# Expert pipeline fully unrolled in Python, with a four-deep ring for gathered token rows

A Trainium2 kernel in raw Bass, reviewed for correctness before it was run.

## The reference

~~~python
import jax, jax.numpy as jnp
from jax import lax
import numpy as np
D_MODEL = 1024
BATCH = 1
SEQ = 1024
DEPTH = 1
N_ATT_HEADS = 8
ATT_HEAD_DIM = 128
KV_LORA = 256
IDX_HEADS = 8
IDX_DIM = 64
TOPK_MAX = 256
Q_BLOCK = 128
N_RET_HEADS = 4
RET_QK_DIM = 128
RET_V_DIM = 256
RET_CHUNK = 128
N_GROUPS = 4
EXPERTS_PER_GROUP = 4
N_EXPERTS = N_GROUPS * EXPERTS_PER_GROUP
EXPERT_FF = 256
TOP_K_EXPERTS = 2
EPS = 1e-6
ATT_Q_W = N_ATT_HEADS * ATT_HEAD_DIM
RET_QK_W = N_RET_HEADS * RET_QK_DIM
RET_V_W = N_RET_HEADS * RET_V_DIM
SPLITS = (ATT_Q_W, KV_LORA, IDX_HEADS * IDX_DIM, IDX_DIM, IDX_HEADS,
          RET_QK_W, RET_QK_W, RET_V_W, RET_V_W, D_MODEL, D_MODEL)
IN_WIDTH = sum(SPLITS)
kernel_name = "hybrid_dsa_retention_hmoe_block"
def rms_norm(x, g):
    xf = x.astype(jnp.float32)
    y = xf * lax.rsqrt(jnp.mean(xf * xf, axis=-1, keepdims=True) + EPS)
    return (y * g.astype(jnp.float32)).astype(x.dtype)
def group_norm_heads(x, g):
    xf = x.astype(jnp.float32)
    mu = jnp.mean(xf, axis=-1, keepdims=True)
    var = jnp.mean(jnp.square(xf - mu), axis=-1, keepdims=True)
    return ((xf - mu) * lax.rsqrt(var + EPS) * g.astype(jnp.float32)).astype(x.dtype)
def alibi_slopes(n_heads):
    return 2.0 ** (-8.0 * jnp.arange(1, n_heads + 1, dtype=jnp.float32) / n_heads)
def retention_decays(n_heads):
    return 1.0 - 2.0 ** (-5.0 - jnp.arange(n_heads, dtype=jnp.float32))
def sparse_indexed_attention(q, k, v, q_idx, k_idx, w_idx, slopes):
    B, S, H, Dh = q.shape
    n_sel = min(TOPK_MAX, S // 4)
    nb = S // Q_BLOCK
    key_pos = jnp.arange(S)
    k_idx32 = k_idx.astype(jnp.float32)
    def to_blocks(a):
        return a.reshape((B, nb, Q_BLOCK) + a.shape[2:]).swapaxes(0, 1)
    def one_block(args):
        qb, qib, wb, blk = args
        q_pos = blk * Q_BLOCK + jnp.arange(Q_BLOCK)
        causal = key_pos[None, :] <= q_pos[:, None]
        dots = jnp.einsum('bqhd,bsd->bqhs', qib.astype(jnp.float32), k_idx32) * (IDX_DIM ** -0.5)
        score = jnp.einsum('bqhs,bqh->bqs', jax.nn.relu(dots), wb.astype(jnp.float32))
        score = jnp.where(causal[None], score, -jnp.inf)
        _, sel = lax.top_k(score, n_sel)
        k_sel = jax.vmap(lambda kk, ii: kk[ii])(k, sel)
        v_sel = jax.vmap(lambda vv, ii: vv[ii])(v, sel)
        logits = jnp.einsum('bqhd,bqkd->bhqk', qb, k_sel).astype(jnp.float32) * (Dh ** -0.5)
        dist = (q_pos[None, :, None] - sel).astype(jnp.float32)
        logits = logits - slopes[None, :, None, None] * dist[:, None]
        valid = sel <= q_pos[None, :, None]
        logits = jnp.where(valid[:, None], logits, -jnp.inf)
        p = jax.nn.softmax(logits, axis=-1).astype(v.dtype)
        return jnp.einsum('bhqk,bqkd->bqhd', p, v_sel)
    out = lax.map(one_block, (to_blocks(q), to_blocks(q_idx), to_blocks(w_idx), jnp.arange(nb)))
    return out.swapaxes(0, 1).reshape(B, S, H, Dh)
def retention_chunkwise(q, k, v, gammas):
    B, S, H, Dk = q.shape
    Dv = v.shape[-1]
    C = RET_CHUNK
    n = S // C
    log_g = jnp.log(gammas)
    i = jnp.arange(C, dtype=jnp.float32)
    rel = i[:, None] - i[None, :]
    decay_intra = jnp.where(rel[None] >= 0, jnp.exp(rel[None] * log_g[:, None, None]), 0.0)
    q_decay = jnp.exp((i + 1.0)[None] * log_g[:, None])
    k_decay = jnp.exp((C - 1.0 - i)[None] * log_g[:, None])
    chunk_decay = jnp.exp(C * log_g)
    def chunks(a):
        return a.astype(jnp.float32).reshape(B, n, C, H, a.shape[-1]).transpose(1, 0, 3, 2, 4)
    qc = chunks(q)
    kc = chunks(k) * (Dk ** -0.5)
    vc = chunks(v)
    def step(state, xs):
        qi, ki, vi = xs
        intra = jnp.einsum('bhqd,bhkd->bhqk', qi, ki) * decay_intra[None]
        o = (jnp.einsum('bhqk,bhkv->bhqv', intra, vi)
             + jnp.einsum('bhqd,bhdv->bhqv', qi * q_decay[None, :, :, None], state))
        state = (chunk_decay[None, :, None, None] * state
                 + jnp.einsum('bhkd,bhkv->bhdv', ki * k_decay[None, :, :, None], vi))
        return state, o
    init = jnp.zeros((B, H, Dk, Dv), jnp.float32)
    _, o = lax.scan(step, init, (qc, kc, vc))
    return o.transpose(1, 0, 3, 2, 4).reshape(B, S, H, Dv)
def hierarchical_moe(h, w_group, b_group, w_er, b_er, w_gate, w_up, w_down):
    B, S, D = h.shape
    t = h.reshape(B * S, D)
    g_logits = (t @ w_group).astype(jnp.float32) + b_group.astype(jnp.float32)
    g_prob = jax.nn.softmax(g_logits, axis=-1)
    g_sel = jnp.argmax(g_logits, axis=-1)
    g_w = jnp.take_along_axis(g_prob, g_sel[:, None], axis=1)
    e_logits = ((t @ w_er).astype(jnp.float32) + b_er.astype(jnp.float32)).reshape(-1, N_GROUPS, EXPERTS_PER_GROUP)
    e_in = jnp.take_along_axis(e_logits, g_sel[:, None, None], axis=1)[:, 0]
    top_v, top_i = lax.top_k(e_in, TOP_K_EXPERTS)
    top_p = jax.nn.softmax(top_v, axis=-1) * g_w
    expert_id = g_sel[:, None] * EXPERTS_PER_GROUP + top_i
    comb = jnp.sum(jax.nn.one_hot(expert_id, N_EXPERTS, dtype=jnp.float32) * top_p[..., None], axis=1)
    hg = jnp.einsum('td,edf->tef', t, w_gate)
    hu = jnp.einsum('td,edf->tef', t, w_up)
    act = jax.nn.silu(hg) * hu * comb[..., None].astype(hg.dtype)
    out = jnp.einsum('tef,efd->td', act, w_down)
    return out.reshape(B, S, D).astype(h.dtype)
def setup_inputs(seed: int = 0) -> dict:
    key = jax.random.key(seed)
    ks = jax.random.split(key, 24)
    L = DEPTH
    f32 = jnp.float32
    def nrm(k, shape, fan_in):
        return jax.random.normal(k, shape, f32) * (fan_in ** -0.5)
    def gain(k, shape):
        return 1.0 + 0.02 * jax.random.normal(k, shape, f32)
    return {
        "x": jax.random.normal(ks[0], (BATCH, SEQ, D_MODEL), f32),
        "norm1_g": gain(ks[1], (L, D_MODEL)),
        "w_in": nrm(ks[2], (L, D_MODEL, IN_WIDTH), D_MODEL),
        "kv_norm_g": gain(ks[3], (L, KV_LORA)),
        "w_kv_up": nrm(ks[4], (L, KV_LORA, 2 * ATT_HEAD_DIM), KV_LORA),
        "q_norm_g": gain(ks[5], (L, ATT_HEAD_DIM)),
        "k_norm_g": gain(ks[6], (L, ATT_HEAD_DIM)),
        "idx_k_norm_g": gain(ks[7], (L, IDX_DIM)),
        "ret_norm_g": gain(ks[8], (L, N_RET_HEADS, RET_V_DIM)),
        "w_att_branch": nrm(ks[9], (L, ATT_Q_W, D_MODEL), ATT_Q_W),
        "w_ret_branch": nrm(ks[10], (L, RET_V_W, D_MODEL), RET_V_W),
        "w_out": nrm(ks[11], (L, D_MODEL, D_MODEL), D_MODEL),
        "norm2_g": gain(ks[12], (L, D_MODEL)),
        "w_group_router": nrm(ks[13], (L, D_MODEL, N_GROUPS), D_MODEL),
        "b_group_router": 0.01 * jax.random.normal(ks[14], (L, N_GROUPS), f32),
        "w_expert_router": nrm(ks[15], (L, D_MODEL, N_EXPERTS), D_MODEL),
        "b_expert_router": 0.01 * jax.random.normal(ks[16], (L, N_EXPERTS), f32),
        "w_exp_gate": nrm(ks[17], (L, N_EXPERTS, D_MODEL, EXPERT_FF), D_MODEL),
        "w_exp_up": nrm(ks[18], (L, N_EXPERTS, D_MODEL, EXPERT_FF), D_MODEL),
        "w_exp_down": nrm(ks[19], (L, N_EXPERTS, EXPERT_FF, D_MODEL), EXPERT_FF),
    }
def reference(x, norm1_g, w_in, kv_norm_g, w_kv_up, q_norm_g, k_norm_g, idx_k_norm_g,
              ret_norm_g, w_att_branch, w_ret_branch, w_out, norm2_g, w_group_router,
              b_group_router, w_expert_router, b_expert_router, w_exp_gate, w_exp_up,
              w_exp_down):
    B, S, D = x.shape
    slopes = alibi_slopes(N_ATT_HEADS)
    gammas = retention_decays(N_RET_HEADS)
    points = np.cumsum(np.array(SPLITS))[:-1].tolist()
    h = x
    for l in range(DEPTH):
        n = rms_norm(h, norm1_g[l])
        proj = n @ w_in[l]
        (q_att, c_kv, q_idx, k_idx, w_idx, r_q, r_k, r_v, r_gate,
         g_att, g_ret) = jnp.split(proj, points, axis=-1)
        q = rms_norm(q_att.reshape(B, S, N_ATT_HEADS, ATT_HEAD_DIM), q_norm_g[l])
        kv = rms_norm(c_kv, kv_norm_g[l]) @ w_kv_up[l]
        k_sh, v_sh = jnp.split(kv, 2, axis=-1)
        k_sh = rms_norm(k_sh, k_norm_g[l])
        k_idx = rms_norm(k_idx, idx_k_norm_g[l])
        w_idx = w_idx * (IDX_HEADS ** -0.5)
        att = sparse_indexed_attention(q, k_sh, v_sh,
                                       q_idx.reshape(B, S, IDX_HEADS, IDX_DIM),
                                       k_idx, w_idx, slopes)
        y_att = att.reshape(B, S, ATT_Q_W) @ w_att_branch[l]
        ret = retention_chunkwise(r_q.reshape(B, S, N_RET_HEADS, RET_QK_DIM),
                                  r_k.reshape(B, S, N_RET_HEADS, RET_QK_DIM),
                                  r_v.reshape(B, S, N_RET_HEADS, RET_V_DIM), gammas)
        ret = group_norm_heads(ret, ret_norm_g[l]).astype(h.dtype)
        y_ret = (jax.nn.silu(r_gate) * ret.reshape(B, S, RET_V_W)) @ w_ret_branch[l]
        mixed = jax.nn.sigmoid(g_att) * y_att + jax.nn.sigmoid(g_ret) * y_ret
        h = h + mixed @ w_out[l]
        n2 = rms_norm(h, norm2_g[l])
        h = h + hierarchical_moe(n2, w_group_router[l], b_group_router[l],
                                 w_expert_router[l], b_expert_router[l],
                                 w_exp_gate[l], w_exp_up[l], w_exp_down[l])
    return h
_drawn_inputs = setup_inputs
def setup_inputs(seed=0):
    import zlib
    import numpy as np
    out = dict(_drawn_inputs(seed))
    spreads = {}
    factors = {'kv_norm_g': 4.135,
     'q_norm_g': 4.737,
     'k_norm_g': 7.95,
     'ret_norm_g': 21.436,
     'b_group_router': 15.638,
     'b_expert_router': 45.068,
     'norm2_g': 6.763}
    for name, (base, spread) in spreads.items():
        noise = np.random.default_rng([zlib.crc32(name.encode()), seed]).standard_normal(out[name].shape)
        drawn = base * np.exp(spread * noise) if base else spread * noise
        out[name] = __import__('jax').numpy.asarray(drawn.astype(out[name].dtype))
    for name, factor in factors.items():
        out[name] = (out[name] * factor).astype(out[name].dtype)
    return out
~~~

## The kernel before

This version passed the check below.

Parts that the change does not touch are left out, as marked.

~~~python
from contextlib import ExitStack
import numpy as np
import concourse.bass as bass
from concourse import mybir
ALU = mybir.AluOpType
ACT = mybir.ActivationFunctionType
F32 = mybir.dt.float32
F32R = mybir.dt.float32r
I32 = mybir.dt.int32
U32 = mybir.dt.uint32
X = mybir.AxisListType.X
P = 128
S = 1024
D = 1024
NT = S // P
KT = D // P
HA, DH = 8, 128
KVL = 256
HI, DI = 8, 64
TOPK = 256
HR, DK, DV = 4, 128, 256
NG, EPG, NE, FF = 4, 4, 16, 256
EPS = 1e-6
BIG = 1e30
TAKEN = -3e38
BANK = 512
C_Q = 0
C_KV = C_Q + HA * DH
C_QI = C_KV + KVL
C_KI = C_QI + HI * DI
C_RQ = C_KI + DI + HI
C_RK = C_RQ + HR * DK
C_RV = C_RK + HR * DK
C_RG = C_RV + HR * DV
C_GA = C_RG + HR * DV
C_GR = C_GA + D
KVW = KVL + DI + HI
K_ID = 0
K_REL = K_ID + P
K_CAUS = K_REL + S
K_RM = K_CAUS + P
K_QD = K_RM + HR * P
K_KD = K_QD + HR
K_TRI = K_KD + HR
K_THR = K_TRI + P
K_EXC = K_THR + NE * NT
K_P16 = K_EXC + NE * NE
K_P4 = K_P16 + NE
K_TI = K_P4 + NG
NTILE = S * 2 // P + NE - 1
LOOP_FROM, LOOP_TO = 4, NTILE // 2 * 2 - 2
K_SI = K_TI + 32
K_TOK = K_SI + HA
K_IO = K_TOK + 2 * NT
K_END = K_IO + P
NGAIN = 21
GAMMA = [1.0 - 2.0 ** (-5.0 - h) for h in range(HR)]
GC = [g ** P for g in GAMMA]
def constants():
    c = np.zeros((P, K_END), np.float64)
    p = np.arange(P)[:, None]
    i = np.arange(P)[None, :]
    c[:, K_ID:K_ID + P] = p == i
    c[:, K_REL:K_REL + S] = np.arange(S)[None, :] - p
    c[:, K_CAUS:K_CAUS + P] = np.where(i <= p, 0.0, -BIG)
    for h, g in enumerate(GAMMA):
# ... lines 67 to 70 left out
    c[:, K_THR:K_THR + NE * NT] = np.tile(np.arange(NT) * float(P), NE)[None, :]
    e = np.arange(NE)
    c[:, K_EXC:K_EXC + NE * NE] = (e[None, :] < e[:, None]).astype(np.float64).reshape(1, -1)
    c[:, K_P16:K_P16 + NE] = NE - e
    c[:, K_P4:K_P4 + NG] = NG - np.arange(NG)
    c[:, K_TI:K_TI + 32] = np.arange(32)
    c[:, K_SI:K_SI + HA] = 2.0 ** (np.arange(HA) + 1.0)
    c[:, K_TOK:K_TOK + 2 * NT] = np.tile(np.arange(NT) * float(P), 2)[None, :] + p
    c[:, K_IO:K_IO + P] = i
    return c.astype(np.float32)
class Banks:
    def __init__(self, full, free):
        self.full, self.free = full, free
        self.count = [0] * 8
        self.released = [None] * 8
        self.at = {}
    def use(self, name, bank, n=1):
        before = sorted({self.released[b] for b in range(bank, bank + n)} - {None})
        self.count[bank] += 1
        for b in range(bank, bank + n):
            self.released[b] = (bank, self.count[bank])
        self.at[name] = (bank, self.count[bank], before)
    def col(self, name):
        return self.at[name][0] * BANK
    def wait_free(self, eng, name):
        for b, n in self.at[name][2]:
            eng.wait_ge(self.free[b], n)
    def wait_full(self, eng, name):
        eng.wait_ge(self.full[self.at[name][0]], self.at[name][1])
    def wait_read(self, eng, name):
        eng.wait_ge(self.free[self.at[name][0]], self.at[name][1])
    def filled(self, inst, name):
        inst.then_inc(self.full[self.at[name][0]], 1)
    def read(self, inst, name):
        inst.then_inc(self.free[self.at[name][0]], 1)
class Seq:
    def __init__(self, eng, sem):
        self.eng, self.sem, self.n = eng, sem, 0
    def mark(self, inst):
        self.n += 1
        inst.then_inc(self.sem, 1)
    def wait(self):
        self.eng.wait_ge(self.sem, self.n)
    def __call__(self, inst):
        self.mark(inst)
        self.wait()
class Step:
    def __init__(self, half, parity):
        self.half, self.parity = half, parity
        self.n = half * 2 + parity
    def __add__(self, d):
        s = self.parity + d
        return Step(self.half + s // 2, s % 2)
    def __sub__(self, d):
        return self + -d
    def reached(self, n):
        return self.n >= n if isinstance(self.half, int) else n <= LOOP_FROM - 2
def each_step(eng, work, last):
    for i in range(LOOP_FROM):
        work(Step(i // 2, i % 2))
    with eng.Fori(LOOP_FROM // 2, LOOP_TO // 2) as half:
        work(Step(half, 0))
        work(Step(half, 1))
    for i in range(LOOP_TO, last + 1):
        work(Step(i // 2, i % 2))
def program(nc, w, scratch, out):
    ctx = ExitStack()
    with ctx:
        def sem(name):
            return ctx.enter_context(nc.semaphore(name))
        base = (nc.sbuf_base + 63) // 64 * 64
        place = [base]
        def sb(name, shape, dt=F32, at=None):
            n = 4 * int(np.prod(shape[1:]))
            off = place[0] if at is None else at
            if at is None:
                place[0] += (n + 31) // 32 * 32
            assert off + n <= nc.sbuf_usable_end, (name, off + n, nc.sbuf_usable_end)
            return nc.alloc_sbuf_tensor_at(name, shape, dt, offset=off)
        cst = sb("cst", [P, K_END])
        gains = sb("gains", [P, 64])
        small = sb("small", [P, 512])
        slot = sb("slot", [P, 2, NT], U32)
        owner = sb("owner", [P, 32], I32)
        fresh = sb("fresh", [P, 32], I32)
        token = sb("token", [P, 32], U32)
        rows_now = sb("rows_now", [P, 2], U32)
        nt_at = place[0]
        n_hi = sb("n_hi", [P, KT, S], F32R)
        n_lo = sb("n_lo", [P, KT, S], F32R)
        NR, NH = 4, 4
        wr_at = place[0]
        w_raw = [sb(f"w_raw{i}", [P, BANK]) for i in range(NR)]
        w_hi = [sb(f"w_hi{i}", [P, BANK], F32R) for i in range(NH)]
        w_lo = [sb(f"w_lo{i}", [P, BANK], F32R) for i in range(NH)]
        dist_at = place[0]
# ... lines 167 to 174 left out
        ps = ctx.enter_context(nc.psum_tensor("ps", [P, 8 * BANK], F32))
# ... lines 176 to 207 left out
        qT_lo = [[sb(f"qT_lo{2 * i + g}", [P, 4, P], F32R, at=at) for g, at in enumerate(pair)] for i, pair in enumerate(
            [(wr_at + 4 * BANK * (NR - 1), wr_at + 4 * BANK * (NR + NH - 1)),
             (wr_at + 4 * BANK * (NR + 2 * NH - 1), r1 + 4 * 18432)])]
        prob = [r1t(f"prob{i}", [P, S], 4096 + i * S) for i in range(4)]
        pT = r1t("pT", [P, NT, 2, 4 * P], 8192)
# ... lines 213 to 223 left out
        lgt = r1t("lgt", [P, NT, NG + NE], 17592)
        n2T = sb("n2T", [P, NT, D], at=nt_at)
        n2sq = sb("n2sq", [P, D], at=dist_at + 4 * 2048)
        rs = sb("rs", [P, 16, NT * NE], at=dist_at)
        o_pre = sb("o_pre", [P, (NT + 1) * NE], at=dist_at + 16 * 4 * NT * NE)
        ones = sb("ones", [P, P], at=dist_at + 4 * 4240)
        tile_tok = sb("tile_tok", [P, 2 * NT, 32], F32R, at=dist_at + 4 * 4 * NT * NE)
        hot = sb("hot", [P, 2 * NT, P], F32R, at=dist_at + 4 * (16 * NT * NE + (NT + 1) * NE))
        W3 = 3 * 4 * BANK
        e_raw = [sb(f"e_raw{i}", [P, W3], at=nt_at + i * 4 * W3) for i in range(2)]
        e_x = [sb(f"e_x{i}", [P, D], at=nt_at + 8 * W3 + i * 4 * D) for i in range(2)]
        e_y = [sb(f"e_y{i}", [P, D], at=nt_at + 8 * W3 + 8 * D + i * 4 * D) for i in range(2)]
        e_hi = [sb(f"e_hi{i}", [P, W3], F32R, at=wr_at + i * 4 * W3) for i in range(2)]
        e_lo = [sb(f"e_lo{i}", [P, W3], F32R, at=wr_at + (2 + i) * 4 * W3) for i in range(2)]
        e_at = wr_at + 16 * W3
        x_hi = [sb(f"x_hi{i}", [P, KT, P], F32R, at=e_at + i * 4 * D) for i in range(2)]
        x_lo = [sb(f"x_lo{i}", [P, KT, P], F32R, at=e_at + (2 + i) * 4 * D) for i in range(2)]
        gated = sb("gated", [P, FF], at=e_at + 16 * D)
        arow = sb("arow", [P, FF], at=e_at + 16 * D + 4 * FF)
        at_hi = sb("at_hi", [P, 2, P], F32R, at=e_at + 16 * D + 8 * FF)
        at_lo = sb("at_lo", [P, 2, P], F32R, at=e_at + 16 * D + 12 * FF)
        t_h = [sb(f"t_h{t}", [P, D], at=nt_at + 4 * W3 + t * 4 * D) if t < 6 else r1t(f"t_h{t}", [P, D], 15424 + (t - 6) * D)
               for t in range(NT)]
        t_y = [[sb(f"t_y{i}{j}", [P, D], at=nt_at + (2 * i + j) * 4 * D) for j in range(2)] for i in range(3)]
        ident = cst[:, K_ID:K_ID + P]
        G1, GKV, GK, GKI, GRT, GQ = 0, 8, 10, 11, 12, 20
        S_QR = 432
        q_dram, att_dram, ret_dram, h_dram = scratch["q"], scratch["att"], scratch["ret"], scratch["h"]
        n2_dram, y_dram = scratch["n2"], scratch["y"]
        const_in, up_in = sem("const_in"), sem("up_in")
        x_in = [sem(f"x_in{t}") for t in range(NT)]
# ... lines 255 to 268 left out
        mx_done, ex_done, p_done = sem("mx_done"), sem("ex_done"), sem("p_done")
        att_stored = [sem(f"att_stored{i}") for i in range(2)]
        a_in = [sem(f"a_in{i}") for i in range(2)]
        a_hi_ready, a_lo_ready = sem("a_hi_ready"), sem("a_lo_ready")
        mixed, mix_hi, mix_lo = sem("mixed"), sem("mix_hi"), sem("mix_lo")
        xres_in, h_stored = [sem(f"xres_in{t}") for t in range(NT)], sem("h_stored")
        rt_in, h_half_sq, h_sq, h_rstd, n2_done, n2_stored = (sem(n) for n in ("rt_in", "h_half_sq", "h_sq", "h_rstd", "n2_done", "n2_stored"))
        g_shift, g_exp, e_shift, e_exp = (sem(n) for n in ("g_shift", "g_exp", "e_shift", "e_exp"))
        chosen, ranked, owner_done = sem("chosen"), sem("ranked"), sem("owner_done")
        hot_done, token_done, rows_placed = sem("hot_done"), sem("token_done"), sem("rows_placed")
        ew_in = [[sem(f"ew_in{i}{j}") for j in range(3)] for i in range(2)]
        ex_in = [sem(f"ex_in{i}") for i in range(2)]
        ehi_done, elo_done = [sem(f"ehi_done{j}") for j in range(3)], [sem(f"elo_done{j}") for j in range(3)]
        exT_full, exT_hi, exT_lo = sem("exT_full"), sem("exT_hi"), sem("exT_lo")
        gu_full, gu_silu, gu_read = sem("gu_full"), sem("gu_silu"), sem("gu_read")
        eaT_full, eaT_hi, eaT_lo = sem("eaT_full"), sem("eaT_hi"), sem("eaT_lo")
        ey_full, ey_read, ey_out = sem("ey_full"), sem("ey_read"), [sem(f"ey_out{i}") for i in range(2)]
        ty_in, th_in = [sem(f"ty_in{i}") for i in range(3)], sem("th_in")
        t_half, t_sum, t_out = sem("t_half"), sem("t_sum"), sem("t_out")
        def cols(src, c0, n, at=0):
            return (src, c0, n, at)
# ... lines 290 to 356 left out
        STEPS = NT * HA
        def q_turned_at(m):
            return (m // HA + 1, m % HA // 2 - 1) if m % HA in (3, 5) and m // HA + 1 < NT else None
        RET_ROUND = 23
# ... lines 361 to 385 left out
        B_XT, B_GU, B_AT, B_Y = 0, 2 * BANK, 3 * BANK, 4 * BANK
# ... lines 387 to 389 left out
        def used(c):
# ... lines 391 to 394 left out
            return chunk_used, i * (KT - 1) + k + 1
        def tile_at(i):
            return i.half + i.parity * ((NTILE + 1) // 2)
        def tile_off(t):
# ... lines 399 to 401 left out
        def _(sp):
# ... lines 403 to 444 left out
            for n, (name, k) in enumerate(act_chunks):
                load_chunk(number["ba0"] * KT + n)
                if n >= 2:
                    sp.wait_ge(a_lo_ready, n - 1)
                src = att_dram if name[:2] == "ba" else ret_dram
                sp.dma_start(a_raw[n % 2][:], src[k * P:(k + 1) * P, :]).then_inc(a_in[n % 2], 16)
            for c in range(number["wo0"] * KT, len(chunks)):
# ... lines 452 to 460 left out
            sp.dma_start(b_rt[:], w["b_rt"].unsqueeze(1)).then_inc(rt_in, 16)
            for t in range(NT):
                bk.wait_read(sp, ("wo1", t))
                sp.dma_start(h_dram[t * P:(t + 1) * P, :], h_sb[:, t, :]).then_inc(h_stored, 16)
                sp.wait_ge(n2_done, t + 1)
                sp.dma_start(n2_dram[t * P:(t + 1) * P, :], xres[:, t, :]).then_inc(n2_stored, 16)
            sp.wait_ge(owner_done, 1)
            def load_expert(i):
                n = tile_at(i)
                e = sp.value_load(owner[0:1, bass.ds(n, 1)], min_val=0, max_val=NE - 1)
                b = i.parity
                new = {"cond": sp.value_load(fresh[0:1, bass.ds(n, 1)], min_val=0, max_val=1)} if i.reached(2) else {}
                for j in range(2):
                    if i.reached(2):
                        sp.wait_ge(elo_done[j], i.n - 1)
                    for at, src in ((0, w["w_gate"]), (FF, w["w_up"])):
                        rows = src[bass.ds(e * D, D), :].rearrange("(p k) f -> p (k f)", p=P)[:, j * 1024:(j + 1) * 1024]
                        sp.dma_start(e_raw[b][:, j * 2048 + at * 4:j * 2048 + at * 4 + 1024], rows, **new).then_inc(ew_in[b][j], 16)
                    if not i.reached(2) and i.n == 1 and j == 0:
                        sp.wait_ge(ex_in[0], 16)
                if i.reached(2):
                    sp.wait_ge(elo_done[2], i.n - 1)
                rows = w["w_down"][bass.ds(e * FF, FF), :].rearrange("(p k) n -> p (k n)", p=P)
                sp.dma_start(e_raw[b][:, 4096:], rows, **new).then_inc(ew_in[b][2], 16)
            each_step(sp, load_expert, NTILE - 1)
            sp.wait_ge(h_stored, 16 * NT)
            for j in range(3):
                sp.wait_ge(elo_done[j], NTILE - 1)
            for t in range(NT):
                sp.dma_start(t_h[t][:], h_dram[t * P:(t + 1) * P, :]).then_inc(th_in, 16)
            for t in range(NT):
                sp.wait_ge(t_sum, t + 1)
                sp.dma_start(out[t * P:(t + 1) * P, :], t_h[t][:]).then_inc(t_out, 16)
            sp.wait_ge(t_out, 16 * NT)
        @block.tensor
        def _(pe):
            mm, tr = nc.tensor.matmul, nc.tensor.transpose
            def three(out, a, b, first, last, skip=False):
                mm(out, a[0], b[0], start=first, stop=False, skip_group_check=skip)
# ... lines 500 to 705 left out
            for t in range(NT):
                pe.wait_ge(n2_done, t + 1)
                bk.wait_free(pe, ("n2T", t))
                for k in range(KT):
                    last = tr(ps[:, bk.col(("n2T", t)) + k * P:bk.col(("n2T", t)) + (k + 1) * P], xres[:, t, k * P:(k + 1) * P], ident)
                bk.filled(last, ("n2T", t))
                if t >= 4:
# ... lines 713 to 715 left out
            for t in range(NT):
                if t % 4 == 0:
                    bk.wait_read(pe, ("rt", t // 4))
                last = tr(bank(("lgt",))[:, t * (NG + NE):(t + 1) * (NG + NE)], lgT[:, t * P:(t + 1) * P], ident[0:NG + NE, 0:NG + NE])
            bk.filled(last, ("lgt",))
            pe.wait_ge(chosen, 1)
# ... lines 722 to 724 left out
            bk.filled(mm(bank(name, NT * NE), cst[:, K_TRI:K_TRI + P], rs[:, 7, :], start=False, stop=True, skip_group_check=True), name)
            pe.wait_ge(hot_done, 1)
            name = ("token",)
            bk.wait_free(pe, name)
            for n in range(2 * NT):
                last = mm(bank(name, 32), hot[:, n, :], tile_tok[:, n, :],
                          start=n == 0, stop=n == 2 * NT - 1)
            bk.filled(last, name)
            def turn_rows(i):
                pe.wait_ge(ex_in[i.parity], 16 * (i.half + 1))
                if i.reached(1):
                    pe.wait_ge(exT_lo, i.n)
                for k in range(KT):
                    last = tr(ps[:, B_XT + k * P:B_XT + (k + 1) * P], e_x[i.parity][:].rearrange("s (p k) -> s k p", k=KT)[:, k, :], ident)
                last.then_inc(exT_full, 1)
            def gate_up(i):
                b = i.parity
                pe.wait_ge(exT_lo, i.n + 1)
                if i.reached(1):
                    pe.wait_ge(gu_read, i.n)
                for k in range(KT):
                    if k % 4 == 0:
                        pe.wait_ge(elo_done[k // 4], i.n + 1)
                    wk = [e[b][:, k // 4 * 2048:(k // 4 + 1) * 2048].rearrange("p (a k f) -> p k a f", a=2, f=FF)[:, k % 4]
                          for e in (e_hi, e_lo)]
                    last = three(ps[:, B_GU:B_GU + 2 * FF].rearrange("p (a f) -> p a f", a=2),
                                 (x_hi[b][:, k, :], x_lo[b][:, k, :]), wk, k == 0, k == KT - 1)
                last.then_inc(gu_full, 1)
            def turn_act(i):
# ... lines 754 to 756 left out
                for k in range(2):
                    last = tr(ps[:, B_AT + k * P:B_AT + (k + 1) * P], arow[:].rearrange("s (p k) -> s k p", k=2)[:, k, :], ident)
                last.then_inc(eaT_full, 1)
            def down(i):
                b = i.parity
                pe.wait_ge(eaT_lo, i.n + 1)
                pe.wait_ge(elo_done[2], i.n + 1)
                if i.reached(1):
                    pe.wait_ge(ey_read, i.n)
                for n in range(2):
                    for k in range(2):
                        ws = slice(4096 + k * D + n * BANK, 4096 + k * D + (n + 1) * BANK)
                        last = three(ps[:, B_Y + n * BANK:B_Y + (n + 1) * BANK], (at_hi[:, k, :], at_lo[:, k, :]),
                                     (e_hi[b][:, ws], e_lo[b][:, ws]), k == 0, k == 1)
                last.then_inc(ey_full, 1)
            turn_rows(Step(0, 0))
            def work(i):
                if i.reached(1):
                    turn_act(i - 1)
                if not (i + 1).reached(NTILE):
                    turn_rows(i + 1)
                if not i.reached(NTILE):
                    gate_up(i)
                if i.reached(1):
                    down(i - 1)
            each_step(pe, work, NTILE)
        @block.scalar
        def _(act):
            seq = Seq(act, s_act)
            A = nc.scalar.activation
            def hi(c):
                if c >= len(chunks):
                    return
                i, k = chunks[c]
                width = sum(p[2] for p in blocks[i][2])
# ... lines 792 to 880 left out
            def out_q(b):
# ... lines 882 to 889 left out
                for t in range(2 * b, NT):
                    bk.wait_read(act, (f"q{b}", t))
                    act.dma_start(q_dram[t * P:(t + 1) * P, b * BANK:(b + 1) * BANK], places[t]).then_inc(q1_stored if b else q0_stored, 16)
            def square_q0():
                for t in range(NT):
# ... lines 895 to 1036 left out
            for t in range(NT):
# ... lines 1038 to 1040 left out
                if t >= 1:
                    name = ("n2T", t - 1)
                    bk.wait_full(act, name)
                    bk.read(nc.scalar.copy(n2T[:, t - 1, :], ps[:, bk.col(name):bk.col(name) + D]), name)
            name = ("n2T", NT - 1)
            bk.wait_full(act, name)
            bk.read(nc.scalar.copy(n2T[:, NT - 1, :], ps[:, bk.col(name):bk.col(name) + D]), name)
            for g in range(2):
                name = ("rt", g)
# ... lines 1050 to 1054 left out
            A(rs[:, 8, 0:NT], rs[:, 8, 0:NT], ACT.Exp).then_inc(e_exp, 1)
            def w_part(i, j):
                b = i.parity
                act.wait_ge(ew_in[b][j], (32, 32, 16)[j] * (i.half + 1))
                if i.reached(2):
                    act.wait_ge(ey_full if j == 2 else gu_full, i.n - 1)
                ws = slice(j * 2048, (j + 1) * 2048)
                nc.scalar.copy(e_hi[b][:, ws], e_raw[b][:, ws]).then_inc(ehi_done[j], 1)
            def x_part(i):
                act.wait_ge(exT_full, i.n + 1)
                if i.reached(2):
                    act.wait_ge(gu_full, i.n - 1)
                nc.scalar.copy(x_hi[i.parity][:].rearrange("p k q -> p (k q)"), ps[:, B_XT:B_XT + D]).then_inc(exT_hi, 1)
            for j in range(3):
                w_part(Step(0, 0), j)
            act.wait_ge(n2_stored, 16 * NT)
            act.wait_ge(h_stored, 16 * NT)
            x_part(Step(0, 0))
            def work(i):
                if i.reached(1):
                    act.wait_ge(eaT_full, i.n)
                    if i.reached(2):
                        act.wait_ge(ey_full, i.n - 1)
                    nc.scalar.copy(at_hi[:].rearrange("p k q -> p (k q)"), ps[:, B_AT:B_AT + FF]).then_inc(eaT_hi, 1)
                if not (i + 1).reached(NTILE):
                    x_part(i + 1)
                    w_part(i + 1, 0)
                    w_part(i + 1, 1)
                act.wait_ge(gu_full, i.n + 1)
                if i.reached(1):
                    act.wait_ge(gu_read, i.n)
                A(gated[:], ps[:, B_GU:B_GU + FF], ACT.Silu).then_inc(gu_silu, 1)
                if not (i + 1).reached(NTILE):
                    w_part(i + 1, 2)
            each_step(act, work, NTILE - 1)
            act.wait_ge(eaT_full, NTILE)
            act.wait_ge(ey_full, NTILE - 1)
            nc.scalar.copy(at_hi[:].rearrange("p k q -> p (k q)"), ps[:, B_AT:B_AT + FF]).then_inc(eaT_hi, 1)
        @block.vector
        def _(dve):
            seq = Seq(dve, s_dve)
            V = nc.vector
            def turned_lo(half):
                for k in range(KT):
# ... lines 1099 to 1103 left out
            for pair in range(NT // 2):
                dve.wait_ge(rstd1, pair + 1)
                for t in range(2 * pair, 2 * pair + 2):
                    V.tensor_scalar(xin[:, t, :], xin[:, t, :], small[:, 8 + t:9 + t], None, ALU.mult).then_inc(xn_done, 1)
            dve.wait_ge(const_in, 16 * 2)
            seq(V.scalar_tensor_tensor(gains[:, GK:GK + 1], gains[:, GQ:GQ + 1], DH ** -0.5, gains[:, GK:GK + 1], ALU.mult, ALU.mult))
            V.tensor_scalar(gains[:, GKI:GKI + 1], gains[:, GKI:GKI + 1], DI ** -0.5, None, ALU.mult).then_inc(gains_done, 1)
            turned_lo(0)
            turned_lo(1)
# ... lines 1113 to 1139 left out
            for t in range(2, NT):
                nk = (t + 1) * P
                sc = dist[:, tile_off(t):tile_off(t) + nk]
                for h in range(HI):
# ... lines 1144 to 1148 left out
                    if h == 0:
                        V.tensor_scalar(sc, relu[n % 2][:, :nk], wv, None, ALU.mult).then_inc(relu_used, 1)
                    else:
                        V.scalar_tensor_tensor(sc, relu[n % 2][:, :nk], wv, sc, ALU.mult, ALU.add).then_inc(relu_used, 1)
# ... lines 1153 to 1220 left out
            for m in range(STEPS + 1):
                if m < STEPS:
# ... lines 1223 to 1234 left out
                    bk.wait_read(dve, name)
                    V.tensor_scalar(small[:, 128 + h:129 + h], small[:, 160 + h:161 + h], -(2.0 ** -(h + 1)), None, ALU.mult).then_inc(mx_done, 1)
                if m >= 1:
                    t, h = divmod(m - 1, HA)
                    nk = (t + 1) * P
                    dve.wait_ge(ex_done, m)
                    seq(V.reciprocal(small[:, 152 + h % 2:153 + h % 2], small[:, 144 + h:145 + h]))
                    V.tensor_scalar(prob[h % 4][:, :nk], prob[h % 4][:, :nk], small[:, 152 + h % 2:153 + h % 2], None, ALU.mult).then_inc(p_done, 1)
                    dve.wait_ge(p_done, m)
                if q_turned_at(m - 1):
# ... lines 1245 to 1329 left out
            for t in range(NT):
                inst = V.tensor_tensor(o_pre[:, (t + 1) * NE:(t + 2) * NE], o_pre[:, t * NE:(t + 1) * NE], r3(7)[:, t, :], ALU.add)
                seq(inst) if t < NT - 1 else inst.then_inc(chosen, 1)
            bk.wait_full(dve, ("rank",))
            c = bk.col(("rank",))
# ... lines 1335 to 1349 left out
            seq(V.tensor_copy(owner[:], small[:, 384:416]))
            V.tensor_tensor(fresh[:, 1:32], small[:, 385:416], small[:, 384:415], ALU.not_equal).then_inc(owner_done, 1)
            seq(V.tensor_scalar(small[:, 352:368], small[:, 352:368], float(P), None, ALU.mult))
            V.tensor_tensor(r3(5), ps[:, c:c + NT * NE].rearrange("p (t e) -> p t e", e=NE),
# ... lines 1354 to 1359 left out
            NS = 2 * NT
# ... lines 1361 to 1371 left out
            seq(V.tensor_tensor(tile_hot[:, :, 0:31], at_least[:, :, 0:31], at_least[:, :, 1:32], ALU.subtract))
            V.tensor_tensor(tile_tok[:], tile_hot, cst[:, K_TOK:K_TOK + NS].unsqueeze(2).to_broadcast([P, NS, 32]), ALU.mult).then_inc(hot_done, 1)
            bk.wait_full(dve, ("token",))
            V.tensor_copy(token[:], bank(("token",), 32)).then_inc(token_done, 1)
            dve.wait_ge(g_exp, 1)
            seq(V.tensor_reduce(r(12, NT), g_prob, X, ALU.add))
            seq(V.reciprocal(r(12, NT), r(12, NT)))
            dve.wait_ge(e_exp, 1)
            seq(V.tensor_scalar(r(13, NT), r(8, NT), 1.0, None, ALU.add))
            seq(V.reciprocal(r(13, NT), r(13, NT)))
            p1, p2 = small[:, 304:312], small[:, 312:320]
            seq(V.tensor_tensor(p1, r(12, NT), r(13, NT), ALU.mult))
            seq(V.tensor_tensor(p2, p1, r(8, NT), ALU.mult))
            def w_part(i, j):
                b = i.parity
                dve.wait_ge(ehi_done[j], i.n + 1)
                ws = slice(j * 2048, (j + 1) * 2048)
                V.tensor_tensor(e_lo[b][:, ws], e_raw[b][:, ws], e_hi[b][:, ws].bitcast(F32), ALU.subtract).then_inc(elo_done[j], 1)
            def x_part(i):
                dve.wait_ge(exT_hi, i.n + 1)
                V.tensor_tensor(x_lo[i.parity][:].rearrange("p k q -> p (k q)"), ps[:, B_XT:B_XT + D],
                                x_hi[i.parity][:].rearrange("p k q -> p (k q)").bitcast(F32), ALU.subtract).then_inc(exT_lo, 1)
            def a_part2(i):
                dve.wait_ge(eaT_hi, i.n + 1)
                V.tensor_tensor(at_lo[:].rearrange("p k q -> p (k q)"), ps[:, B_AT:B_AT + FF],
                                at_hi[:].rearrange("p k q -> p (k q)").bitcast(F32), ALU.subtract).then_inc(eaT_lo, 1)
            def rows_out(i):
                dve.wait_ge(ey_full, i.n + 1)
                if i.reached(2):
                    dve.wait_ge(ey_out[i.parity], 16 * i.half)
                V.tensor_copy(e_y[i.parity][:], ps[:, B_Y:B_Y + D]).then_inc(ey_read, 1)
            dve.wait_ge(n2_stored, 16 * NT)
            dve.wait_ge(h_stored, 16 * NT)
            w_part(Step(0, 0), 0)
            w_part(Step(0, 0), 2)
            x_part(Step(0, 0))
            def work(i):
                if i.reached(1):
                    a_part2(i - 1)
                if not (i + 1).reached(NTILE):
                    x_part(i + 1)
                    w_part(i + 1, 0)
                dve.wait_ge(gu_silu, i.n + 1)
                if i.reached(1):
                    dve.wait_ge(eaT_full, i.n)
                V.tensor_tensor(arow[:], gated[:], ps[:, B_GU + FF:B_GU + 2 * FF], ALU.mult).then_inc(gu_read, 1)
                if i.reached(1):
                    rows_out(i - 1)
                if not (i + 1).reached(NTILE):
                    w_part(i + 1, 2)
            each_step(dve, work, NTILE - 1)
            a_part2(Step((NTILE - 1) // 2, 0))
            rows_out(Step((NTILE - 1) // 2, 0))
            dve.wait_ge(th_in, 16 * NT)
            for t in range(NT):
                dve.wait_ge(ty_in[t % 3], 32 * (t // 3 + 1))
                y0, y1 = (y[:] for y in t_y[t % 3])
                V.scalar_tensor_tensor(t_h[t][:], y0, small[:, 304 + t:305 + t], t_h[t][:], ALU.mult, ALU.add).then_inc(t_half, 1)
                dve.wait_ge(t_half, t + 1)
                V.scalar_tensor_tensor(t_h[t][:], y1, small[:, 312 + t:313 + t], t_h[t][:], ALU.mult, ALU.add).then_inc(t_sum, 1)
        @block.gpsimd
        def _(pool):
            seq = Seq(pool, s_pool)
            G = nc.gpsimd
            nhalf = small[:, 500:501]
            seq(G.memset(nhalf, -0.5))
            def rstd(dst, src, n, width, last=None):
                seq(G.tensor_scalar(dst, src, 1.0 / width, EPS, ALU.mult, ALU.add))
                inst = G.tensor_tensor(dst, dst, nhalf.to_broadcast([P, n]), ALU.pow)
                if last is None:
                    seq(inst)
                else:
                    inst.then_inc(*last)
            def lo(c):
# ... lines 1446 to 1518 left out
            def out_block(name):
# ... lines 1520 to 1536 left out
                if name[0] == "q":
                    out_q(int(name[1]))
            for what, m in ret_order:
                if what == "block":
# ... lines 1541 to 1547 left out
            for b in blocks[10:]:
                ahead(b[0])
            for t in range(NT):
                pool.wait_ge(h_half_sq, t + 1)
                pool.wait_ge(h_sq, t + 1)
                seq(G.tensor_tensor(small[:, 288 + t:289 + t], small[:, 280 + t:281 + t], small[:, 296 + t:297 + t], ALU.add))
                rstd(small[:, 288 + t:289 + t], small[:, 288 + t:289 + t], 1, D, (h_rstd, 1))
            def store_y(i):
                pool.wait_ge(ey_read, i.n + 1)
                pool.dma_start(y_dram[bass.ds(tile_at(i) * P, P), :], e_y[i.parity][:]).then_inc(ey_out[i.parity], 16)
            def place_tokens(i):
                if i.reached(NTILE):
                    return
                if i.reached(2):
                    pool.wait_ge(exT_full, i.n - 1)
                G.tensor_copy(rows_now[:, i.parity:i.parity + 1], token[:, bass.ds(tile_at(i), 1)]).then_inc(rows_placed, 1)
            def gather_rows(i):
                if i.reached(NTILE):
                    return
                G.indirect_dma_start(out=e_x[i.parity][:], out_offset=None, in_=n2_dram,
                                     in_offset=bass.IndirectOffsetOnAxis(ap=rows_now[:, i.parity:i.parity + 1], axis=0)).then_inc(ex_in[i.parity], 16)
            pool.wait_ge(token_done, 1)
            pool.wait_ge(n2_stored, 16 * NT)
            pool.wait_ge(h_stored, 16 * NT)
            for i in range(2):
                place_tokens(Step(0, i))
            pool.wait_ge(rows_placed, 2)
            for i in range(2):
                gather_rows(Step(0, i))
            def work(i):
                place_tokens(i + 2)
                if not i.reached(NTILE):
                    if not (i + 2).reached(NTILE):
                        pool.wait_ge(rows_placed, i.n + 3)
                    pool.wait_ge(ehi_done[1], i.n + 1)
                    G.tensor_tensor(e_lo[i.parity][:, 2048:4096], e_raw[i.parity][:, 2048:4096], e_hi[i.parity][:, 2048:4096].bitcast(F32),
                                    ALU.subtract).then_inc(elo_done[1], 1)
                gather_rows(i + 2)
                if i.reached(2):
                    store_y(i - 2)
            each_step(pool, work, NTILE)
            store_y(Step((NTILE - 1) // 2, 0))
            for i in range(2):
                pool.wait_ge(ey_out[i], 16 * ((NTILE + 1 - i) // 2))
            for j in range(3):
                pool.wait_ge(elo_done[j], NTILE)
            for t in range(NT):
                if t >= 3:
                    pool.wait_ge(t_sum, t - 2)
                for j in range(2):
                    G.indirect_dma_start(out=t_y[t % 3][j][:], out_offset=None, in_=y_dram,
                                         in_offset=bass.IndirectOffsetOnAxis(ap=slot[:, j, t:t + 1], axis=0)).then_inc(ty_in[t % 3], 16)
def kernel(**inputs):
    import concourse.bacc as bacc
    from concourse.bass_utils import run_bass_kernel_spmd as run
    nc = bacc.Bacc("TRN2", target_bir_lowering=False, num_devices=1)
    arrays, w = {}, {}
    shapes = {
        "x": ("x", (S, D)), "w_in": ("w_in", (D, C_GR + D)),
        "w_kv_up": ("w_kv_up", (KVL, 2 * DH)), "w_att": ("w_att_branch", (D, D)), "w_ret": ("w_ret_branch", (D, D)), "w_out": ("w_out", (D, D)),
        "norm2_g": ("norm2_g", (D,)),
        "w_gate": ("w_exp_gate", (NE * D, FF)), "w_up": ("w_exp_up", (NE * D, FF)), "w_down": ("w_exp_down", (NE * FF, D)),
    }
    for name, (src, shape) in shapes.items():
        arrays[f"in_{name}"] = np.ascontiguousarray(inputs[src]).reshape(shape)
    arrays["in_w_rt"] = np.concatenate([np.asarray(inputs["w_group_router"]).reshape(D, NG),
                                        np.asarray(inputs["w_expert_router"]).reshape(D, NE)], axis=1)
    arrays["in_b_rt"] = np.concatenate([np.asarray(inputs["b_group_router"]).reshape(NG),
                                        np.asarray(inputs["b_expert_router"]).reshape(NE)])
    arrays["in_cst"] = constants()
    g = {n: np.asarray(inputs[n], np.float32).reshape(-1) for n in inputs if n.endswith("_g")}
    arrays["in_gains"] = np.ascontiguousarray(np.concatenate([
        g["norm1_g"].reshape(KT, P), g["kv_norm_g"].reshape(2, P), g["k_norm_g"].reshape(1, P),
        np.tile(g["idx_k_norm_g"], 2).reshape(1, P), g["ret_norm_g"].reshape(KT, P), g["q_norm_g"].reshape(1, P)]).T)
    for name, a in arrays.items():
        w[name[3:]] = nc.dram_tensor(name, a.shape, F32, kind="ExternalInput").ap()
    out = nc.dram_tensor("out", (S, D), F32, kind="ExternalOutput").ap()
    scratch = {n: nc.dram_tensor(f"{n}_dram", (S, D), F32, kind=SCRATCH).ap() for n in ("q", "att", "ret", "h", "n2")}
    scratch["y"] = nc.dram_tensor("y_dram", (NTILE * P, D), F32, kind=SCRATCH).ap()
# ... lines 1627 to 1629 left out
SCRATCH = "Internal"
~~~

## The change

The hardware loop over the 31 expert tiles is replaced by a plain unrolled one, so `Step` carries an integer and every tile index is static. Static columns let the indirect gather read its row numbers straight from `token`, which removes the `rows_now` staging copy and its semaphore. The ring of gathered rows grows from two buffers to `NX = 4`, so gathers are issued four tiles ahead and their latency hides behind the matmuls. The two extra buffers sit directly behind the activation scratch of the expert phase.

~~~diff
--- before.py
+++ after.py
@@ -47,9 +47,9 @@
 K_P16 = K_EXC + NE * NE
 K_P4 = K_P16 + NE
 K_TI = K_P4 + NG
 NTILE = S * 2 // P + NE - 1
-LOOP_FROM, LOOP_TO = 4, NTILE // 2 * 2 - 2
+NX = 4
 K_SI = K_TI + 32
 K_TOK = K_SI + HA
 K_IO = K_TOK + 2 * NT
 K_END = K_IO + P
@@ -114,26 +114,19 @@
     def __call__(self, inst):
         self.mark(inst)
         self.wait()
 class Step:
-    def __init__(self, half, parity):
-        self.half, self.parity = half, parity
-        self.n = half * 2 + parity
+    def __init__(self, n):
+        self.n, self.half, self.parity = n, n // 2, n % 2
     def __add__(self, d):
-        s = self.parity + d
-        return Step(self.half + s // 2, s % 2)
+        return Step(self.n + d)
     def __sub__(self, d):
-        return self + -d
+        return Step(self.n - d)
     def reached(self, n):
-        return self.n >= n if isinstance(self.half, int) else n <= LOOP_FROM - 2
-def each_step(eng, work, last):
-    for i in range(LOOP_FROM):
-        work(Step(i // 2, i % 2))
-    with eng.Fori(LOOP_FROM // 2, LOOP_TO // 2) as half:
-        work(Step(half, 0))
-        work(Step(half, 1))
-    for i in range(LOOP_TO, last + 1):
-        work(Step(i // 2, i % 2))
+        return self.n >= n
+def each_step(work, last):
+    for i in range(last + 1):
+        work(Step(i))
 def program(nc, w, scratch, out):
     ctx = ExitStack()
     with ctx:
         def sem(name):
@@ -153,9 +146,8 @@
         slot = sb("slot", [P, 2, NT], U32)
         owner = sb("owner", [P, 32], I32)
         fresh = sb("fresh", [P, 32], I32)
         token = sb("token", [P, 32], U32)
-        rows_now = sb("rows_now", [P, 2], U32)
         nt_at = place[0]
         n_hi = sb("n_hi", [P, KT, S], F32R)
         n_lo = sb("n_lo", [P, KT, S], F32R)
         NR, NH = 4, 4
@@ -230,9 +222,10 @@
         tile_tok = sb("tile_tok", [P, 2 * NT, 32], F32R, at=dist_at + 4 * 4 * NT * NE)
         hot = sb("hot", [P, 2 * NT, P], F32R, at=dist_at + 4 * (16 * NT * NE + (NT + 1) * NE))
         W3 = 3 * 4 * BANK
         e_raw = [sb(f"e_raw{i}", [P, W3], at=nt_at + i * 4 * W3) for i in range(2)]
-        e_x = [sb(f"e_x{i}", [P, D], at=nt_at + 8 * W3 + i * 4 * D) for i in range(2)]
+        e_x = [sb(f"e_x{i}", [P, D], at=nt_at + 8 * W3 + i * 4 * D if i < 2 else wr_at + 16 * W3 + 16 * D + 16 * FF + (i - 2) * 4 * D)
+               for i in range(NX)]
         e_y = [sb(f"e_y{i}", [P, D], at=nt_at + 8 * W3 + 8 * D + i * 4 * D) for i in range(2)]
         e_hi = [sb(f"e_hi{i}", [P, W3], F32R, at=wr_at + i * 4 * W3) for i in range(2)]
         e_lo = [sb(f"e_lo{i}", [P, W3], F32R, at=wr_at + (2 + i) * 4 * W3) for i in range(2)]
         e_at = wr_at + 16 * W3
@@ -274,11 +267,11 @@
         xres_in, h_stored = [sem(f"xres_in{t}") for t in range(NT)], sem("h_stored")
         rt_in, h_half_sq, h_sq, h_rstd, n2_done, n2_stored = (sem(n) for n in ("rt_in", "h_half_sq", "h_sq", "h_rstd", "n2_done", "n2_stored"))
         g_shift, g_exp, e_shift, e_exp = (sem(n) for n in ("g_shift", "g_exp", "e_shift", "e_exp"))
         chosen, ranked, owner_done = sem("chosen"), sem("ranked"), sem("owner_done")
-        hot_done, token_done, rows_placed = sem("hot_done"), sem("token_done"), sem("rows_placed")
+        hot_done, token_done = sem("hot_done"), sem("token_done")
         ew_in = [[sem(f"ew_in{i}{j}") for j in range(3)] for i in range(2)]
-        ex_in = [sem(f"ex_in{i}") for i in range(2)]
+        ex_in = [sem(f"ex_in{i}") for i in range(NX)]
         ehi_done, elo_done = [sem(f"ehi_done{j}") for j in range(3)], [sem(f"elo_done{j}") for j in range(3)]
         exT_full, exT_hi, exT_lo = sem("exT_full"), sem("exT_hi"), sem("exT_lo")
         gu_full, gu_silu, gu_read = sem("gu_full"), sem("gu_silu"), sem("gu_read")
         eaT_full, eaT_hi, eaT_lo = sem("eaT_full"), sem("eaT_hi"), sem("eaT_lo")
@@ -466,11 +459,11 @@
                 sp.dma_start(n2_dram[t * P:(t + 1) * P, :], xres[:, t, :]).then_inc(n2_stored, 16)
             sp.wait_ge(owner_done, 1)
             def load_expert(i):
                 n = tile_at(i)
-                e = sp.value_load(owner[0:1, bass.ds(n, 1)], min_val=0, max_val=NE - 1)
+                e = sp.value_load(owner[0:1, n:n + 1], min_val=0, max_val=NE - 1)
                 b = i.parity
-                new = {"cond": sp.value_load(fresh[0:1, bass.ds(n, 1)], min_val=0, max_val=1)} if i.reached(2) else {}
+                new = {"cond": sp.value_load(fresh[0:1, n:n + 1], min_val=0, max_val=1)} if i.reached(2) else {}
                 for j in range(2):
                     if i.reached(2):
                         sp.wait_ge(elo_done[j], i.n - 1)
                     for at, src in ((0, w["w_gate"]), (FF, w["w_up"])):
@@ -481,9 +474,9 @@
                 if i.reached(2):
                     sp.wait_ge(elo_done[2], i.n - 1)
                 rows = w["w_down"][bass.ds(e * FF, FF), :].rearrange("(p k) n -> p (k n)", p=P)
                 sp.dma_start(e_raw[b][:, 4096:], rows, **new).then_inc(ew_in[b][2], 16)
-            each_step(sp, load_expert, NTILE - 1)
+            each_step(load_expert, NTILE - 1)
             sp.wait_ge(h_stored, 16 * NT)
             for j in range(3):
                 sp.wait_ge(elo_done[j], NTILE - 1)
             for t in range(NT):
@@ -730,13 +723,13 @@
                 last = mm(bank(name, 32), hot[:, n, :], tile_tok[:, n, :],
                           start=n == 0, stop=n == 2 * NT - 1)
             bk.filled(last, name)
             def turn_rows(i):
-                pe.wait_ge(ex_in[i.parity], 16 * (i.half + 1))
+                pe.wait_ge(ex_in[i.n % NX], 16 * (i.n // NX + 1))
                 if i.reached(1):
                     pe.wait_ge(exT_lo, i.n)
                 for k in range(KT):
-                    last = tr(ps[:, B_XT + k * P:B_XT + (k + 1) * P], e_x[i.parity][:].rearrange("s (p k) -> s k p", k=KT)[:, k, :], ident)
+                    last = tr(ps[:, B_XT + k * P:B_XT + (k + 1) * P], e_x[i.n % NX][:].rearrange("s (p k) -> s k p", k=KT)[:, k, :], ident)
                 last.then_inc(exT_full, 1)
             def gate_up(i):
                 b = i.parity
                 pe.wait_ge(exT_lo, i.n + 1)
@@ -768,9 +761,9 @@
                         ws = slice(4096 + k * D + n * BANK, 4096 + k * D + (n + 1) * BANK)
                         last = three(ps[:, B_Y + n * BANK:B_Y + (n + 1) * BANK], (at_hi[:, k, :], at_lo[:, k, :]),
                                      (e_hi[b][:, ws], e_lo[b][:, ws]), k == 0, k == 1)
                 last.then_inc(ey_full, 1)
-            turn_rows(Step(0, 0))
+            turn_rows(Step(0))
             def work(i):
                 if i.reached(1):
                     turn_act(i - 1)
                 if not (i + 1).reached(NTILE):
@@ -778,9 +771,9 @@
                 if not i.reached(NTILE):
                     gate_up(i)
                 if i.reached(1):
                     down(i - 1)
-            each_step(pe, work, NTILE)
+            each_step(work, NTILE)
         @block.scalar
         def _(act):
             seq = Seq(act, s_act)
             A = nc.scalar.activation
@@ -1065,12 +1058,12 @@
                 if i.reached(2):
                     act.wait_ge(gu_full, i.n - 1)
                 nc.scalar.copy(x_hi[i.parity][:].rearrange("p k q -> p (k q)"), ps[:, B_XT:B_XT + D]).then_inc(exT_hi, 1)
             for j in range(3):
-                w_part(Step(0, 0), j)
+                w_part(Step(0), j)
             act.wait_ge(n2_stored, 16 * NT)
             act.wait_ge(h_stored, 16 * NT)
-            x_part(Step(0, 0))
+            x_part(Step(0))
             def work(i):
                 if i.reached(1):
                     act.wait_ge(eaT_full, i.n)
                     if i.reached(2):
@@ -1085,9 +1078,9 @@
                     act.wait_ge(gu_read, i.n)
                 A(gated[:], ps[:, B_GU:B_GU + FF], ACT.Silu).then_inc(gu_silu, 1)
                 if not (i + 1).reached(NTILE):
                     w_part(i + 1, 2)
-            each_step(act, work, NTILE - 1)
+            each_step(work, NTILE - 1)
             act.wait_ge(eaT_full, NTILE)
             act.wait_ge(ey_full, NTILE - 1)
             nc.scalar.copy(at_hi[:].rearrange("p k q -> p (k q)"), ps[:, B_AT:B_AT + FF]).then_inc(eaT_hi, 1)
         @block.vector
@@ -1401,11 +1394,11 @@
                     dve.wait_ge(ey_out[i.parity], 16 * i.half)
                 V.tensor_copy(e_y[i.parity][:], ps[:, B_Y:B_Y + D]).then_inc(ey_read, 1)
             dve.wait_ge(n2_stored, 16 * NT)
             dve.wait_ge(h_stored, 16 * NT)
-            w_part(Step(0, 0), 0)
-            w_part(Step(0, 0), 2)
-            x_part(Step(0, 0))
+            w_part(Step(0), 0)
+            w_part(Step(0), 2)
+            x_part(Step(0))
             def work(i):
                 if i.reached(1):
                     a_part2(i - 1)
                 if not (i + 1).reached(NTILE):
@@ -1418,11 +1411,11 @@
                 if i.reached(1):
                     rows_out(i - 1)
                 if not (i + 1).reached(NTILE):
                     w_part(i + 1, 2)
-            each_step(dve, work, NTILE - 1)
-            a_part2(Step((NTILE - 1) // 2, 0))
-            rows_out(Step((NTILE - 1) // 2, 0))
+            each_step(work, NTILE - 1)
+            a_part2(Step(NTILE - 1))
+            rows_out(Step(NTILE - 1))
             dve.wait_ge(th_in, 16 * NT)
             for t in range(NT):
                 dve.wait_ge(ty_in[t % 3], 32 * (t // 3 + 1))
                 y0, y1 = (y[:] for y in t_y[t % 3])
@@ -1553,41 +1546,32 @@
                 seq(G.tensor_tensor(small[:, 288 + t:289 + t], small[:, 280 + t:281 + t], small[:, 296 + t:297 + t], ALU.add))
                 rstd(small[:, 288 + t:289 + t], small[:, 288 + t:289 + t], 1, D, (h_rstd, 1))
             def store_y(i):
                 pool.wait_ge(ey_read, i.n + 1)
-                pool.dma_start(y_dram[bass.ds(tile_at(i) * P, P), :], e_y[i.parity][:]).then_inc(ey_out[i.parity], 16)
-            def place_tokens(i):
-                if i.reached(NTILE):
-                    return
-                if i.reached(2):
-                    pool.wait_ge(exT_full, i.n - 1)
-                G.tensor_copy(rows_now[:, i.parity:i.parity + 1], token[:, bass.ds(tile_at(i), 1)]).then_inc(rows_placed, 1)
+                pool.dma_start(y_dram[tile_at(i) * P:(tile_at(i) + 1) * P, :], e_y[i.parity][:]).then_inc(ey_out[i.parity], 16)
             def gather_rows(i):
                 if i.reached(NTILE):
                     return
-                G.indirect_dma_start(out=e_x[i.parity][:], out_offset=None, in_=n2_dram,
-                                     in_offset=bass.IndirectOffsetOnAxis(ap=rows_now[:, i.parity:i.parity + 1], axis=0)).then_inc(ex_in[i.parity], 16)
+                if i.reached(NX):
+                    pool.wait_ge(exT_full, i.n - NX + 1)
+                n = tile_at(i)
+                G.indirect_dma_start(out=e_x[i.n % NX][:], out_offset=None, in_=n2_dram,
+                                     in_offset=bass.IndirectOffsetOnAxis(ap=token[:, n:n + 1], axis=0)).then_inc(ex_in[i.n % NX], 16)
             pool.wait_ge(token_done, 1)
             pool.wait_ge(n2_stored, 16 * NT)
             pool.wait_ge(h_stored, 16 * NT)
-            for i in range(2):
-                place_tokens(Step(0, i))
-            pool.wait_ge(rows_placed, 2)
-            for i in range(2):
-                gather_rows(Step(0, i))
+            for i in range(NX):
+                gather_rows(Step(i))
             def work(i):
-                place_tokens(i + 2)
                 if not i.reached(NTILE):
-                    if not (i + 2).reached(NTILE):
-                        pool.wait_ge(rows_placed, i.n + 3)
                     pool.wait_ge(ehi_done[1], i.n + 1)
                     G.tensor_tensor(e_lo[i.parity][:, 2048:4096], e_raw[i.parity][:, 2048:4096], e_hi[i.parity][:, 2048:4096].bitcast(F32),
                                     ALU.subtract).then_inc(elo_done[1], 1)
-                gather_rows(i + 2)
+                gather_rows(i + NX)
                 if i.reached(2):
                     store_y(i - 2)
-            each_step(pool, work, NTILE)
-            store_y(Step((NTILE - 1) // 2, 0))
+            each_step(work, NTILE)
+            store_y(Step(NTILE - 1))
             for i in range(2):
                 pool.wait_ge(ey_out[i], 16 * ((NTILE + 1 - i) // 2))
             for j in range(3):
                 pool.wait_ge(elo_done[j], NTILE)
~~~

## The check

The check is the build for the chip, then a run in the instruction-level simulator with its race detector on. The run must end, and the outputs must be finite and agree with the reference within bounds. The ways it can end:

A. it passes
B. a data race: two accesses to the same memory (SBUF, PSUM or DRAM) that nothing orders, a PSUM bank conflict among them
C. a semaphore race: a wait that different increments can meet, or an increment or clear that is not ordered with a wait and can change what the wait sees
D. deadlock or hang: instructions wait on each other for ever, whether the build finds the cycle, the simulator stops, or the run times out
E. NaN or inf turns up in an output or on the way
F. wrong values: finite, but they differ from the reference by more than the check allows
G. a read of memory that was never written or still holds another tile's data, or an access out of bounds
H. the build refuses the kernel: no space, an operand or instruction that the hardware rules do not allow, or a check of the builder such as low-precision accumulation
I. the chip stops the program with an error

## The review, before the run

**Step arithmetic.** NTILE = 31. `tile_at` gives 0..15 for even steps and 16..30 for odd steps, all inside `token[P, 32]` and `y_dram`. The tail calls `Step(NTILE - 1)` are step 30, parity 0, as before. Safe.

**Ring counts.** Step i uses `ex_in[i % 4]`, and PE waits for 16*(i//4+1). `gather_rows(i)` for i ≥ 4 waits `exT_full` ≥ i-3, so step i-4 has been transposed and its semaphore already consumed. No two gathers share a semaphore in flight. SP's `ex_in[0]` ≥ 16 is still met by gather 0. Safe.

**Deadlock.** Pool's step i needs `ehi_done[1]` ≥ i+1, `exT_full` ≥ i+1 and `ey_read` ≥ i-1. None of these depends on later Pool work, because gather i was issued at step i-4. No cycle.

**Token reads.** `token` is written once before `token_done`, and Pool waits for that. A sliced column as offset is already used with `slot[:, j, t:t+1]`. Safe.

**Output stores.** `rows_out` waits `ey_out` ≥ 16*half. At step 30 that is 240, which is 15 even stores. Safe.

**First use of the new buffers.** Earlier tenants of that memory belong to phases that end before `token_done`, `n2_stored` and `h_stored`. Plausible.

**Space.** W3 = 6144, so `e_x[2]` starts at wr_at + 98304 + 16384 + 4096 = wr_at+118784, and `e_x[3]` ends at wr_at+126976. With wr_at = base+78368 that is base+205344. The Trainium skill's SBUF page gives about 208 KiB usable (212992), so it fits for a small base.

**Who else lives there.** This deserves the least trust. `t_h[6]` and `t_h[7]` are at `r1t(..., 15424 + (t-6)*D)`, and the diff does not touch them. The definition of r1 is hidden, but it can be bounded.
- Before the change, the expert buffers filled wr_at to wr_at+118784 without a gap. SP loads `t_h` after only `elo_done[j]` ≥ 30, while PE may still read step 29's and 30's operands. For the old version to be race-free, the contiguous 8 KiB of `t_h[6..7]` had to start at or beyond wr_at+118784.
- `qT_lo` at `r1 + 4 * 18432` takes 2048 bytes and must end within about 208 KiB (212992) of base. The old wr_at was base+78400, so r1 is at most about wr_at+58816 and `t_h[6]` starts no later than about wr_at+120512.
- `e_x[2]` covers wr_at+118784..122880, so `t_h[6]` overlaps it. `t_h[7]` overlaps `e_x[3]`.

**Is that reuse ordered?** 30 % 4 = 2, so the last tile uses `e_x[2]`. PE reads it in `turn_rows(30)`, inside PE's `work(29)`. SP writes `t_h[6]` after `h_stored` and `sp.wait_ge(elo_done[j], NTILE - 1)`.
- The 30th increments of `elo_done` come from splitting step 29's weights: DVE parts 0 and 2 in its `work(28)`, Pool part 1 in its `work(29)`.
- Upstream of them are `ehi_done` 30, `gu_full` 29 and `ey_full` 28, that is `gate_up(28)` and `down(27)`.
- `turn_rows(30)` comes after these on PE and behind `turn_act(28)`. No chain leads from it to any of those increments.
- Gather 30 also writes `e_x[2]`. Its `ex_in[2]` is waited on only by PE, just before those reads.

Timing may usually let PE finish first, so the values could survive, but nothing enforces it. `e_x[3]` was last used at step 27, whose transpose does precede the 30th `elo_done`, so that overlap is ordered. In the old kernel `e_x` lay entirely at nt_at+49152 onwards, clear of `t_h`.

**Numerics.** The arithmetic is unchanged.

Chances: A 8%, B 83%, C 1%, D 2%, E 0.5%, F 2%, G 0.5%, H 2.5%, I 0.5%.

Forecast: B

## The result

The version failed with a data race.

~~~text
RaceCondition: Single-core race (core 0)
WRITE(t_h6_186) without proper synchronization with prior op READ(e_x2_164) which is PE instruction #6941, but this WRITE is only synchronized with PE instructions through #6938. The current op is SDMA packets on HWDGE queue of SP (qSPDynamicHW) engines 0,1,2,3,4,5,6,7,8,9,10,11,12,13,14,15 (#410 on engine 0).
Prior Instruction I-10743 :  PE Matmult wait:S[exT_lo]>=30 out=[dt.float32@ps_set:[[4096, 128], [1, 128]]] in=[dt.float32@cst_49_set:[[2516, 128], [1, 128]], dt.float32@e_x2_164_set:[[1024, 128], [8, 128]]] start_tensor_calc=True stop_tensor_calc=True is_transpose=True tile_size=(128, 128) tile_position=(0, 0) 
Current Instruction I-2560 :  SP DMACopy out=[dt.float32@t_h6_186_set:[[1024, 128], [1, 1024]]] in=[dt.float32@h_dram_set+786432:[[1024, 128], [1, 1024]]] queue=qSPDynamicHW mode=Copy oob_is_err=True cce_op=AluOpType.bypass single_packet=False ant_dge_precooked=True  update:S[th_in]+=16
~~~

## The repair

A later version passed the same check. Against the failing version:

~~~diff
--- before.py
+++ after.py
@@ -474,18 +474,20 @@
                 if i.reached(2):
                     sp.wait_ge(elo_done[2], i.n - 1)
                 rows = w["w_down"][bass.ds(e * FF, FF), :].rearrange("(p k) n -> p (k n)", p=P)
                 sp.dma_start(e_raw[b][:, 4096:], rows, **new).then_inc(ew_in[b][2], 16)
             each_step(load_expert, NTILE - 1)
             sp.wait_ge(h_stored, 16 * NT)
             for j in range(3):
                 sp.wait_ge(elo_done[j], NTILE - 1)
             for t in range(NT):
+                if t == 6:
+                    sp.wait_ge(exT_full, NTILE)
                 sp.dma_start(t_h[t][:], h_dram[t * P:(t + 1) * P, :]).then_inc(th_in, 16)
             for t in range(NT):
                 sp.wait_ge(t_sum, t + 1)
                 sp.dma_start(out[t * P:(t + 1) * P, :], t_h[t][:]).then_inc(t_out, 16)
             sp.wait_ge(t_out, 16 * NT)
         @block.tensor
         def _(pe):
             mm, tr = nc.tensor.matmul, nc.tensor.transpose
             def three(out, a, b, first, last, skip=False):
~~~

## Why

**The fault.** The change places two new gather buffers behind the expert scratch. The lines are `e_x = [... if i < 2 else wr_at + 16 * W3 + 16 * D + 16 * FF + (i - 2) * 4 * D)` and `for i in range(NX)]`. That memory also holds `t_h[6]`, placed by the unchanged line `r1t(f"t_h{t}", [P, D], 15424 + (t - 6) * D)`. Before the change both `e_x` buffers lay at `nt_at + 8 * W3`, after the end of `t_h[0..5]`.

**The two accesses.**
- The write is SP's load from `h_dram_set+786432`. Since 786432 = 6 * 128 * 1024, this is trip t = 6 of the `t_h` load loop.
- The read is a transpose from `e_x2` that waits for `exT_lo` >= 30. In `turn_rows` the wait is `pe.wait_ge(exT_lo, i.n)`, so i = 30, the last step, and 30 % 4 = 2. The input has no column offset, so it is the k = 0 transpose.

**Why nothing orders them.** SP waits only for `h_stored` and for `sp.wait_ge(elo_done[j], NTILE - 1)`, which is 30.
- The 30th increments come from splitting step 29's weights.
- The latest PE work they depend on is reached through `elo_done[2]`. DVE's `w_part(29, 2)` stands at the end of its `work(28)`, after `rows_out(27)`, which waits for `ey_full` >= 28. That is the end of `down(27)`, the last item of PE's `work(28)`.
- PE's `work(29)` then runs `turn_act(28)` with two transposes, followed by `turn_rows(30)`.

If standalone waits are not numbered, two transposes lie between the known point and the read. This fits "only synchronized with PE instructions through #6938" against a read at #6941. The numbering rule itself is not shown.

The old wait was enough for what it guarded. `t_h[0..5]` covers 24576 bytes from `nt_at + 4 * W3`, which is exactly `e_raw[1]`. Its last step is 29, and `elo_done` >= 30 closes that step.

**The repair.** It adds `sp.wait_ge(exT_full, NTILE)` before the t = 6 load. `turn_rows` runs 31 times, for i = 0 to 30, and each run adds one on its last transpose. The value 31 therefore means that `turn_rows(30)` has finished. The Trainium skill's TensorE page says matmuls complete in program order, so the increment on the last transpose covers all eight.

The wait also covers gather 30, which writes the same buffer. PE waits for `ex_in[2]` >= 16 * 8 before those transposes.

This is a cure and not a silencing: it makes the writer wait for the last reader. It adds no cycle. SP has already issued every expert load at that point, and `turn_rows(30)` needs nothing that SP does later. Placing the wait at t == 6 lets the first six loads start as before. It also holds back t = 7. `e_x[3]` was last read at step 27, whose transposes were already upstream of the old wait.

**Not part of the fault.** The unrolling, the integer `Step`, reading `token` directly, and the `ex_in` counts over four buffers stay as they are in the version that passed.

**Not settled.** The definition of `r1` is left out, so the exact overlap in bytes is not shown; the message proves only that `t_h6` and `e_x2` share some. The run stopped at this race, so whether gather 30 would have been reported by itself is not shown. Whether any value would have come out wrong is not shown either.

## On a chip

Yes, it could do harm: if the `t_h[6]` load lands before PE has read `e_x[2]`, the tile of step 30 multiplies residual rows instead of its tokens in the bytes that the two buffers share, without an error. This rests on the code and on the Trainium skill's architecture page, "The Big Picture", which says that engines run in parallel and synchronise only through semaphores. How often the timing would expose it is not shown.

## The review in hindsight

The review named the fault, the buffers, the tile and the right letter. The deciding step was to ask "Who else lives there" about the two new buffers, although the diff does not touch `t_h`. It bounded the left-out address of `r1` from both sides. The old version's freedom from races gave the lower bound, and the `qT_lo` placement gave the upper one.

It then computed 30 % 4 = 2 and followed the 30th increments of `elo_done` back to `gate_up(28)` and `down(27)`. The tool's synchronised point is consistent with that frontier. It also separated `e_x[3]`, last used at step 27 and ordered, from `e_x[2]`, which is not.

One point was left at "Plausible": the first use of the new buffers against earlier phases. No run faults it, since the repaired version passed without a change there.

## What to carry to other kernels

When a ring of buffers grows into memory placed by explicit offsets, list every other tensor placed over the new bytes, including those of a later phase that the diff does not touch. For each later tenant, take the last trip that uses the new slot (the highest index whose remainder modulo the ring depth is that slot) and check that the tenant's existing wait reaches that trip's final reader. A wait counted for one shared buffer, here `elo_done` >= 30 for `e_raw[1]`, does not cover another buffer whose last use comes later.
